# A change to a kernel

A Trainium2 kernel in raw Bass. Each change is traced through the code before it is run; then its result is given, and at the end why.

## The inputs

From the reference program:

~~~python
D_MODEL = 1024
BATCH = 1
SEQ = 256
DEPTH = 1
HEAD_DIM = 64
MIX_WIDTH = D_MODEL
ATTN_HEADS = 6
ATTN_KV_HEADS = 2
ATTN_GROUP = ATTN_HEADS // ATTN_KV_HEADS
ATTN_WIDTH = ATTN_HEADS * HEAD_DIM
ATTN_KV_WIDTH = ATTN_KV_HEADS * HEAD_DIM
WINDOW = 128
BLOCK_Q = 128
N_BUCKETS = 32
MAX_EXACT = N_BUCKETS // 2
MAX_DISTANCE = WINDOW
RWKV_HEADS = 6
RWKV_HEAD_DIM = 64
RWKV_WIDTH = RWKV_HEADS * RWKV_HEAD_DIM
D_DECAY_LORA = 32
D_AAA_LORA = 32
D_MV_LORA = 16
D_GATE_LORA = 64
RWKV_SHIFT_COLS = 3 * RWKV_WIDTH + D_DECAY_LORA + D_AAA_LORA + D_GATE_LORA
MEM_TOKENS = 256
MEM_HEADS = 4
MEM_WIDTH = MIX_WIDTH - ATTN_WIDTH - RWKV_WIDTH
IN_BASE = ATTN_WIDTH + 2 * ATTN_KV_WIDTH + RWKV_SHIFT_COLS + MEM_WIDTH
D_FF = 2816
CONV_WIDTH = 3
EPS = 1e-6
GN_EPS = 64e-5
L2_EPS = 1e-12
MOBA_HEADS = 8
MOBA_HEAD_DIM = 64
MOBA_BLOCK = 256
MOBA_TOPK = 3
MOBA_Q_CHUNK = 64
DIFF_HEADS = 4
DIFF_HEAD_DIM = 64
ATTN_Q_BLOCK = 128
ROPE_THETA = 10000.0
N_GROUPS = 4
EXPERT_TOPK = 2
def setup_inputs(seed=0):
    out = dict(first_inputs(seed))
    for name, value in second_inputs(seed + 1).items():
        if name != "x":
            out[name + "_2"] = value
    return out
def setup_inputs(seed=0):
    import zlib
    import numpy as np
    out = dict(_drawn_inputs(seed))
    spreads = {}
    factors = {'attn_q_norm': 3.748,
     'attn_k_norm': 3.945,
     'attn_sinks': 8.0,
     'rwkv_w2': 2.744,
     'rwkv_k_k': 3.917,
     'rwkv_ln_b': 7.286,
     'mem_norm_g': 5.857,
     'mem_q_norm': 8.0,
     'mem_k_norm': 8.0,
     'conv_b': 3.394,
     'b_ada_2': 3.362,
     'norm1_g_2': 8.0,
     'lambda_q1_2': 8.0,
     'lambda_k1_2': 8.0,
     'lambda_q2_2': 3.106,
     'lambda_k2_2': 7.409,
     'diff_subln_g_2': 8.0,
     'norm2_g_2': 7.447,
     'b_group_2': 8.0,
     'b_expert_2': 22.271,
     'final_g_2': 8.266}
    for name, (base, spread) in spreads.items():
        noise = np.random.default_rng([zlib.crc32(name.encode()), seed]).standard_normal(out[name].shape)
        drawn = base * np.exp(spread * noise) if base else spread * noise
        out[name] = jnp.asarray(drawn.astype(out[name].dtype))
    for name, factor in factors.items():
        out[name] = (out[name] * factor).astype(out[name].dtype)
    return out
~~~

## The kernel

This version passes the check below. Parts that the changes do not touch are left out, as marked.

~~~python
import math
import numpy as np
import concourse.bass as bass
from concourse import mybir
T = 256
D = 1024
NEG = -1.0e30
LAM0 = 0.8 - 0.6 * math.exp(-0.3 * 0)
NSLOT = 32
NE = 32
def const_layout():
    names = [("ident", 128), ("ones", 128), ("cos", 256), ("sin", 256),
# ... lines 13 to 15 left out
    at, off = {}, 0
    for n, w in names:
        at[n] = (off, w)
        off += w
    return at, off
def const_table():
    at, width = const_layout()
# ... lines 23 to 98 left out
    def wait_ge(self, sem, value):
        if self.seen.get(id(sem), 0) < value:
            self.eng.wait_ge(sem, value)
            self.seen[id(sem)] = value
def block_kernel(nc, A, out):
# ... lines 104 to 111 left out
    CL, CW = const_layout()
    CA, CT = CL["bo"][0], CL["turn"][0]
    BASE = 16512
    ctx = ExitStack()
    with ctx:
        s = {n: ctx.enter_context(nc.semaphore("s_" + n)) for n in SEMS}
        def sb(name, off, n, dt=F):
            if off + n > 53208:
                raise ValueError(name)
            return nc.alloc_sbuf_tensor_at(name, [128, n], dt, offset=BASE + 4 * off)[:, :]
        def v(ap, n):
            return ap.rearrange("p (n t) -> p n t", n=n)
# ... lines 124 to 126 left out
        psum = [psum_all[:, 512 * i:512 * i + 512] for i in range(8)]
# ... lines 128 to 130 left out
        cst = sb("cst", 24576, CA)
# ... lines 132 to 199 left out
        acc = [sb(f"acc{i}", o, 512) for i, o in enumerate((43568, 52400, 44080, 47264, 47776, 48288))]
# ... lines 201 to 220 left out
        rs3 = sb("rs3", 42144, 512)
        odr = [sb(f"odr{z}", 40096 + 1024 * z, 1024, R) for z in range(2)]
        more = [sb("w6", 36000, 4096), sb("w7", 48816, 4096), sb("w8", P1, 4096), sb("w9", 27808, 4096)]
        o_ = CL["OHB"][0]
        sgl = [cst[0:64, o_ + 256 * i:o_ + 256 * i + 256] for i in range(2)]
        hh = [cst[64:128, o_ + 256 * i:o_ + 256 * i + 256] for i in range(2)]
        gq2 = cst[:, CL["cos"][0]:CL["cos"][0] + 256]
        gt = sb("gt", 40096, 512)
# ... lines 229 to 235 stand in the diff
        tb = cst[:, o_ + 512:o_ + 648]
        turned_gs = [cst[:, o_ + 656 + 128 * i:o_ + 784 + 128 * i] for i in range(2)]
        nat, sumc, c36 = (cst[:, o_ + o:o_ + o + n] for o, n in ((912, 16), (928, 36), (964, 36)))
        shw = sb("shw", 42144, 288)
        ht3 = sb("ht3", 44704, 2048)
        ost = [sb(f"ost{i}", 44008 + 1024 * i, 1024) for i in range(2)]
        RT = sb("rout", 44008, 640)
        PwT = [sb(f"pwt{i}", 46128 + 256 * i, 256) for i in range(2)]
        xg = [sb(f"xg{i}", 46768 + 1024 * i, 1024) for i in range(2)]
        C = {n: cst[:, o:o + w] for n, (o, w) in CL.items() if o < CA}
        C.update({n: cst2[:, o - CA:o - CA + w] for n, (o, w) in CL.items() if CA <= o < CT})
# ... lines 247 to 264 left out
        for name, cnt in PARAMS:
            if not name:
                continue
            r0 = gpos[name]
            if name in ("attn_q_norm", "attn_k_norm", "mem_q_norm", "mem_k_norm"):
                for h in range(2):
                    plist.append((rows[r0 % 128:r0 % 128 + 1, 128 * (r0 // 128) + 64 * h:128 * (r0 // 128) + 64 * h + 64], A[name]))
                continue
            flat = A[name]
            if name == "conv_w":
                flat = flat.rearrange("a i (t p) -> (a i t) p", p=128)
            elif name == "rwkv_r_k":
# ... lines 277 to 295 left out
        def wcols(ap, c0, n, at=0):
# ... lines 297 to 300 left out
        w_in2, w_o2 = A["w_in_2"][0, :, :], A["w_out_2"][0, :, :]
        class Chunk:
            def __init__(self, name, parts, slot_no, before, tok):
                self.name, self.parts, self.slot_no, self.before, self.tok = name, parts, slot_no, before, tok
                self.ap = SLOTS[slot_no]
        SLOTS = slot + more
        chunks, held, counts = {}, {}, [0] * 10
        def place(name, slot_no, *parts):
            counts[slot_no] += 16 * len(parts)
            chunks[name] = Chunk(name, parts, slot_no, held.get(slot_no), (s[f"ring{slot_no}"], counts[slot_no]))
            held[slot_no] = name
# ... lines 312 to 317 left out
        for slot_no, (name, part) in [(0, (("in", 0), wcols(w_in[512:1024, :], 1664, 512, 2048))), (1, (("in", 1), wcols(w_in, 1024, 512))),
# ... lines 319 to 322 left out
            place(name, slot_no, part)
        ADA_ROWS = ((0, 3), (3, 6), (6, 8))
        def ada_rows(i, a, b):
            return lambda sl: v(sl[:, 0:512 * (b - a)], b - a), w_ada[128 * a:128 * b, 512 * i:512 * i + 512].rearrange("(k p) n -> p k n", p=128)
        ORD2 = (2, 0, 1, 3, 4, 5, 6, 7, 8, 9)
        late = [*[(("up", i), (wcols(w_up, 256 * i, 256), wcols(w_up, 2816 + 256 * i, 256, 2048))) for i in range(11)],
                *[(("down", i), (wcols(w_dn[512 * i:min(512 * i + 512, 2816), :], 0, 1024),)) for i in range(6)],
                *[(("in2", i), (wcols(w_in2, 512 * c, 512),)) for i, c in enumerate(ORD2)],
                (("pm", 0), (wcols(A["w_proj_moba_2"][0, :, :], 0, 1024),)), (("pd", 0), (wcols(A["w_proj_diff_2"][0, :, :], 0, 1024),)),
                *[(("out2", i), (wcols(w_o2, 512 * i, 512),)) for i in range(2)]]
        for i, (name, parts) in enumerate(late):
            if i == 11:
                for n in range(8, 12):
                    chunks["ada", n] = Chunk(("ada", n), [ada_rows(n, a, b) for a, b in ADA_ROWS], 1, held[1], (s["ada_w"], 48 * (n - 7)))
                    held[1] = ("ada", n)
            place(name, (2, 0, 1)[i % 3] if i < 11 else 1 if name == ("out2", 1) else 2 * (i % 2), *parts)
        EXS = (6, 8, 0, 7, 2, 1, 4, 5, 3, 9)
        def expert_parts(e):
            return [(lambda sl: v(sl, 8), A["w_gate_2"][0, e, :, :].rearrange("(p k) n -> p k n", p=128)),
# ... lines 342 to 367 stand in the diff
            w = chunks["down", c].ap[:, 0:1024 * k].rearrange("p (k n) -> p k n", k=k)
            halves += [(("down", c), w[:, :, 512 * z:512 * z + 512]) for z in range(2)] if c < 5 else [(("down", c), w)]
        for name, k in [(("in2", i), 8) for i in range(10)] + [(("pm", 0), 4), (("pd", 0), 4)] + [(("out2", i), 8) for i in range(2)]:
            n = 4096 // k
            halves += [(name, chunks[name].ap.rearrange("p (k n) -> p k n", k=k)[:, :, n // 2 * z:n // 2 * z + n // 2]) for z in range(2)]
        HALF0 = {"up": 0, "down": 22, "in2": 33, "pm": 53, "pd": 55, "out2": 57}
        def half_w(j):
            k = halves[j][1].shape[1]
            n = halves[j][1].shape[2]
            return [sp_r[j % 3][z][:, 0:k * n].rearrange("p (k n) -> p k n", k=k) for z in range(2)]
        def used(name):
            if name[0] in HALF0:
                return s["split"], 2 * (HALF0[name[0]] + 2 * name[1] + (1 if name == ("down", 5) else 2))
            if name[0] == "in":
                return {0: (s["qp"], 1), 1: (s["rp"], 3), 2: (s["qp"], 2), 3: (s["qp"], 4), 4: (s["rp"], 5)}[name[1]]
            if name[0] == "kv":
                return s["qp"], 6
            if name[0] == "ada":
                return ada_done(name[1]) if name[1] < 11 else (s["ada_sum"], 9)
            if name[0] == "out":
                return s["wo_mm"], 3 + name[1]
            if name == ("ex", 0, 0):
                return s["first"], 1
            return (s["m_dn"], name[1] + 1) if name[2] >= 2 else (s["m_gu"], name[1] + 1)
# ... lines 392 to 397 left out
        def mm(q, o, l, r, start=True, stop=True):
            return q.eng.matmul(o, l, r, start=start, stop=stop, skip_group_check=True)
        def pace(q, b, n, cols=256):
            for _ in range(n):
                mm(q, psum[b][:, 0:cols], ident, cst[:, 0:cols])
# ... lines 403 to 406 left out
        PAR = [(0, 0, 16), (0, 16, n_first), (1, 0, 128), (2, 0, n_par - 256)]
        def par_pe(q, i, b):
            r, _, n = PAR[i]
# ... lines 410 to 416 left out
        def norms_sc(q, n, src, rdy, junk):
            e = q.eng
            q.wait_ge(*rdy)
            for h in range(2):
                q.wait_ge(s["nsc"], 4 * n + h)
                e.activation(junk, src[:, h, :], ACT.Square, accum_out=nss[:, 2 * n + h:2 * n + h + 1]).then_inc(s["nsc"], 1)
        def roots_sc(q, n):
            e = q.eng
            for h in range(2):
                q.wait_ge(s["nve"], 6 * n + 2 * h + 2)
                e.activation(nss[:, 2 * n + h:2 * n + h + 1], nrr[:, 2 * n + h:2 * n + h + 1], ACT.Sqrt).then_inc(s["nsc"], 1)
        def norms_ve(q, n):
            e = q.eng
            for h in range(2):
                b = nrr[:, 2 * n + h:2 * n + h + 1]
                q.wait_ge(s["nsc"], 4 * n + h + 1)
# ... lines 433 to 435 left out
        def scaled_ve(q, n, src, dst):
            e = q.eng
            for h in range(2):
                q.wait_ge(s["nsc"], 4 * n + h + 3)
# ... lines 440 to 442 left out
        def norm_sc(q, n, src, rdy, junk, hs=(0, 1)):
            e = q.eng
            for h in hs:
                for w in rdy[h]:
                    q.wait_ge(*w)
                q.wait_ge(s["nsc"], 4 * n + 2 * h)
                e.activation(junk, src[:, h, :], ACT.Square, accum_out=nss[:, 2 * n + h:2 * n + h + 1]).then_inc(s["nsc"], 1)
                q.wait_ge(s["nve"], nve_of(n, h) + 2)
                e.activation(nss[:, 2 * n + h:2 * n + h + 1], nrr[:, 2 * n + h:2 * n + h + 1], ACT.Sqrt).then_inc(s["nsc"], 1)
        part_ss = sml(144, 4)
        def later_squares_sc(q, n, src, rdy, junk):
            q.wait_ge(s["nsc"], 4 * n + 2)
# ... lines 455 to 457 left out
            t.then_inc(s["nsc"], 1)
        def later_root_sc(q, n):
            q.wait_ge(s["nve"], nve_of(n, 1) + 2)
            q.eng.activation(nss[:, 2 * n + 1:2 * n + 2], nrr[:, 2 * n + 1:2 * n + 2], ACT.Sqrt, scale=1024.0).then_inc(s["nsc"], 1)
        def later_norm_ve(q, n, src, dst):
            e = q.eng
            a, b = nss[:, 2 * n + 1:2 * n + 2], nrr[:, 2 * n + 1:2 * n + 2]
            q.wait_ge(s["nsc"], 4 * n + 3)
# ... lines 466 to 468 left out
            q.wait_ge(s["nsc"], 4 * n + 4)
            for z in range(2):
                sl = slice(512 * z, 512 * z + 512)
                e.tensor_scalar(v(dst, 2)[:, 1, sl], src[:, 1, sl], a, None, MUL).then_inc(s["nve"], 1)
        def by_k(a):
            return a.rearrange("p (n k) -> p k n", k=8)
        def norm_ve(q, n, src, dst, after=(), hs=(0, 1), order=None):
# ... lines 476 to 478 left out
            for h in hs:
                a, b = nss[:, 2 * n + h:2 * n + h + 1], nrr[:, 2 * n + h:2 * n + h + 1]
                q.wait_ge(s["nsc"], 4 * n + 2 * h + 1)
# ... lines 482 to 484 left out
                q.wait_ge(s["nsc"], 4 * n + 2 * h + 2)
# ... lines 486 to 490 left out
        def feat_pe(q, n, src, freed, hs=(0, 1)):
# ... lines 492 to 503 left out
        def feat_ve(q, n, dst, gcol, sem, parts=None, hs=(0, 1)):
            e = q.eng
            for h in hs:
# ... lines 507 to 511 left out
                if parts is not None:
                    for k in range(0, 8, 4):
                        hi, lo = (v(p, 8)[:, k:k + 4, 128 * h:128 * h + 128] for p in parts)
                        q.wait_ge(s["nhi"], FIRST_PARTS + 4 * (n - 2) + 2 * h + k // 4 + 1)
                        e.tensor_tensor(lo, v(dst, 8)[:, k:k + 4, 128 * h:128 * h + 128], hi.bitcast(F), SUB).then_inc(s["nlo"], 1)
        def hi_sc(q, n, src, parts, sem, per, hs=(0, 1)):
            for h in hs:
                for k in range(0, 8, 4):
                    i = 2 * h + k // 4
                    sl = (slice(None), slice(k, k + 4), slice(128 * h, 128 * h + 128))
                    q.wait_ge(s[sem], per * (i + 1))
                    q.eng.activation(v(parts[0], 8)[sl], v(src, 8)[sl], ACT.Copy).then_inc(s["nhi"], 1)
# ... lines 524 to 533 left out
        W_HI = {9: 0, 4: 1, 5: 3, 6: 2, ("q", 0): 1, ("q", 1): 5, 0: 4, 1: 0}
# ... lines 535 to 540 left out
        def whole(ch, c0, r=False):
            return (slotr if r else slot)[ch.slot_no].rearrange("p (k n) -> p k n", k=8)[:, :, c0:c0 + 128]
        def w_hi_sc(q, w):
            ch, c0 = w_of(w)
            q.wait_ge(*ch.tok)
            if w in (9, ("q", 0), ("q", 1)):
                q.wait_ge(s["in_a"], 16)
# ... lines 548 to 551 left out
            if w == 0:
                q.wait_ge(s["nsc"], 6)
# ... lines 554 to 568 left out
        def split_pe(q, o, w, ks):
            ch, c0 = w_of(w)
            q.wait_ge(s["nlo"], HI_AT[w])
            hi, lo = v(w_hi[W_HI[w]], 8), whole(ch, c0, True)
# ... lines 573 to 575 left out
        def rpair_steps(q, n):
            b = n % 3
            take(q, b)
            for h, tile in enumerate(PAIRS[n]):
                c, c0 = R_AT[tile]
                ch = chunks["in", c]
                q.wait_ge(*ch.tok)
# ... lines 583 to 589 left out
        def first_pair_pe(q):
            take(q, 0)
            w = cols8(chunks["in", 0], 512)
            for z in range(2):
                q.wait_ge(*((s["in_a"], 16), chunks["in", 0].tok)[z])
# ... lines 595 to 620 left out
        QPAIRS = [(0, 1, ("in", 0), 256, 3), (2, 3, ("in", 3), 0, 1), (4, 5, ("in", 3), 256, 2), (6, 7, ("kv", 0), 0, 0)]
# ... lines 622 to 624 left out
        def qpair_pe(q, n):
            i, _, name, c0, b = QPAIRS[n]
            q.wait_ge(*chunks[name].tok)
# ... lines 628 to 639 left out
        def qpair_sc(q, n):
            i, _, _, _, b = QPAIRS[n]
# ... lines 642 to 739 left out
        def hsum_ve(q, n, b, dst, scale, eps, floor=None):
# ... lines 741 to 792 left out
        def ada_gp(q):
            e, w = q.eng, v(chunks["ada", 0].ap, 8)
            q.wait_ge(*chunks["ada", 0].tok)
# ... lines 796 to 810 left out
        def ada_ve(q, i):
            e, w = q.eng, v(chunks["ada", i].ap, 8)
            q.wait_ge(*chunks["ada", i].tok)
# ... lines 814 to 835 left out
        def ada_late_gp(q, n):
# ... lines 837 to 839 left out
            q.wait_ge(*(used(ch.before) if n == 0 else (s["ada_d"], 8 * i - 8 + ADA_ROWS[z][0])))
            q.eng.dma_start(dst(ch.ap), src).then_inc(ch.tok[0], 16)
        def ada_late_ve(q):
            for i in range(8, 12):
                ch, o = chunks["ada", i], lacc_of(i) if i > 9 else spare
                for z, (a, b) in enumerate(ADA_ROWS):
                    w = ch.parts[z][0](ch.ap)
                    q.wait_ge(ch.tok[0], ch.tok[1] - 16 * (2 - z))
# ... lines 848 to 1066 left out
        def lora_sc(q, z):
            p0, k_, dst, bn = LORA[z]
            for i in range(3):
                q.wait_ge(s["r_mm"], RN["lo", z, i])
# ... lines 1071 to 1219 left out
        def rwkv_pe(q):
# ... lines 1221 to 1259 left out
            for z, i in PAIRS64:
                sl = slot_of(0, z, i)
# ... lines 1262 to 1266 left out
            for lv in range(1, 6):
                for a in range(2):
# ... lines 1269 to 1272 left out
                    for g in range(2):
                        for i in range(3):
                            for half, k in ((LO, 2 * a + g), (HI, 2 * a + 1 - g))[::-1 if g else 1]:
                                sl = 3 * k + i
# ... lines 1277 to 1280 left out
                for a in range(2):
                    take(q, 4 + 2 * a)
                    take(q, 5 + 2 * a)
                    for g in range(2):
                        for i in range(3):
                            for y in range(2):
                                for half, k in ((LO, 2 * a + g), (HI, 2 * a + 1 - g))[::-1 if g else 1]:
                                    sl = 3 * k + i
# ... lines 1289 to 1295 left out
            for c in range(2):
# ... lines 1297 to 1300 left out
                for z, i in PAIRS64:
                    sl = slot_of(c, z, i)
# ... lines 1303 to 1320 left out
            def y_values(c, b):
                for n, (z, i) in enumerate(PAIRS64):
                    sl = slot_of(c, z, i)
                    o = 128 * i + 64 * z
                    mm(q, b[:, o:o + 64], MK[:, 256 * sl + 128:256 * sl + 256], VTv[:, c, i, 64 * z:64 * z + 64], n == 0, False)
            def y_sa(c, b):
                for z, i in PAIRS64:
                    sl = slot_of(c, z, i)
# ... lines 1329 to 1351 left out
            def rhs_values(z):
                for i in range(3):
                    sl = slot_of(1, z, i)
# ... lines 1355 to 1458 left out
        def rwkv_ve(q):
# ... lines 1460 to 1482 left out
            for c in range(2):
                for i in range(3):
                    for z in range(2):
                        sl = slot_of(c, z, i)
# ... lines 1487 to 1489 left out
                        e.copy_predicated(Mrb[:, 128 * sl:128 * sl + 128], i32(C["IU"]), b[:, 0:128]).then_inc(s["r_m"], 1)
                    yield
            for k in range(4):
                b = psum[4 + k][:, 0:384].rearrange("p (s z t) -> p s z t", s=3, z=2)
                sl = slice(3 * k, 3 * k + 3)
# ... lines 1495 to 1540 left out
        def wout_pe(q, h):
# ... lines 1542 to 1544 left out
            for c in range(2):
                w = v(chunks["out", c].ap, 8)
                q.wait_ge(*chunks["out", c].tok)
# ... lines 1548 to 1651 left out
        def split_sc(q, j, pieces=(0, 1)):
# ... lines 1653 to 1655 left out
            q.wait_ge(*chunks[name].tok)
            q.wait_ge(*(half_done(j - 3) if j > 2 else (s["npe"], 12) if j == 2 else (s["r_n"], 8)))
            for z in pieces:
                ks = ksplit(j)[z]
                q.eng.activation(half_w(j)[0][:, ks, :], src[:, ks, :], ACT.Copy).then_inc(s["hi"], 1)
        def split_ve(q, j, pieces=(0, 1)):
# ... lines 1662 to 1664 left out
            for z in pieces:
                ks = ksplit(j)[z]
                q.wait_ge(s["hi"], 2 * j + z + 1)
                q.eng.tensor_tensor(w[1][:, ks, :], src[:, ks, :], w[0][:, ks, :].bitcast(F), SUB).then_inc(s["split"], 1)
# ... lines 1669 to 1680 left out
        def fshift_ve(q, n, dst, gcol, shift, parts=None, hs=(0, 1), between=None):
            for h in hs:
                for z in range(2):
# ... lines 1684 to 1692 left out
                    if parts is not None:
                        hi, lo = (v(p, 8)[:, 4 * z:4 * z + 4, 128 * h:128 * h + 128] for p in parts)
                        q.wait_ge(s["nhi"], FIRST_PARTS + 4 * (n - 2) + i + 1)
                        q.eng.tensor_tensor(lo, v(dst, 8)[:, 4 * z:4 * z + 4, 128 * h:128 * h + 128], hi.bitcast(F), SUB).then_inc(s["nlo"], 1)
        def fshift_sc(q, n, dst, gcol, shift, parts=None, hs=(0, 1)):
            for h in hs:
                for z in range(2):
# ... lines 1700 to 1708 left out
                    if parts is not None:
                        q.wait_ge(s["fs_a" if z else "fs_v"], 2 * (n - 3) + h + 1)
                        q.eng.activation(v(parts[0], 8)[:, 4 * z:4 * z + 4, 128 * h:128 * h + 128], o, ACT.Copy).then_inc(s["nhi"], 1)
# ... lines 1712 to 1715 left out
        def up_pe(q):
            for j in range(22):
                q.wait_ge(s["split"], 2 * j + 2)
# ... lines 1719 to 1759 left out
        def down_pe(q, between):
# ... lines 1761 to 1768 left out
            for c in range(4):
                q.wait_ge(s["a_lo"], 2 * c + 2)
                for z in range(2):
                    q.wait_ge(s["split"], 2 * (22 + 2 * c + z) + 2)
# ... lines 1773 to 1775 left out
            for h in range(2):
                for z in range(2):
                    q.wait_ge(s["split"], 2 * (30 + z) + 2)
# ... lines 1779 to 1783 left out
                q.wait_ge(s["split"], 2 * 32 + 2)
# ... lines 1785 to 1853 left out
        def proj2_pe(q):
            for g in PIECES:
# ... lines 1856 to 1861 left out
                if h < 20:
                    j, b = 33 + h, psum[p_bank(h)]
                    if part < 2:
                        q.wait_ge(s["split"], 2 * j + 1 + part)
# ... lines 1866 to 1961 left out
        def proj2_ve(q, late_ada):
# ... lines 1963 to 1965 left out
            for g in PIECES:
# ... lines 1967 to 1977 left out
                if u is not None and UNITS2[u][0] == "moba":
                    kind, pr, blk, nk, w, P = unit2_of(u)
                    sl = (slice(None), pr, slice(128 * blk, 128 * blk + 128))
                    q.wait_ge(s["t_c"], u + 1)
                    e.tensor_tensor(omv[1][sl], psum[4][:, 0:128], omv[0][sl].bitcast(F), SUB).then_inc(s["t_l"], 1)
# ... lines 1983 to 2026 left out
        def merge_pe(q, z, src, ns=range(0, 8, 2)):
            for n in ns:
                j = 53 + 2 * z + n // 4
                q.wait_ge(s["split"], 2 * j + 2)
# ... lines 2031 to 2096 left out
        def out2_pe(q):
            for h in range(2):
                take(q, OB[h])
            for z in range(2):
                q.wait_ge(s["split"], 2 * (57 + z) + 2)
# ... lines 2102 to 2105 left out
            for h in range(2):
                free[OB[h]] = [(s["x_mix"], 2 * h + 1)]
                take(q, OB[2 + h])
                for z in range(2):
                    q.wait_ge(s["split"], 2 * (59 + z) + 2)
# ... lines 2111 to 2137 left out
                    e.tensor_tensor(o, o, gt[:, 0:w], ADD).then_inc(s["x_mix"], 1)
        w36v = v(w36, 8)
        rw = Count()
        def router_gp(q):
            e = q.eng
            q.wait_ge(s["od_sq"], 2)
            e.dma_start(w36v[:, :, 0:4], A["w_group_2"][0, :, :].rearrange("(k p) n -> p k n", p=128)).then_inc(s["rt"], 16)
            e.dma_start(w36v[:, :, 4:36], A["w_expert_2"][0, :, :].rearrange("(k p) n -> p k n", p=128)).then_inc(s["rt"], 16)
            e.dma_start(b36[0:1, 0:4], A["b_group_2"]).then_inc(s["rt"], 16)
# ... lines 2147 to 2153 stand in the diff
            o = ro[0]
            ro[0] += 2 * n
            return v(RT[:, o:o + 2 * n], 2)
        mxg, ohg, ktg, kmg, nmg, eeg, gw = rget(1), rget(4), rget(4), rget(1), rget(1), rget(4), rget(1)
        em, of = rget(32), rget(4)
        mx1, oh1, kt1, km1, nm1, ee1, zz1 = rget(1), rget(32), rget(32), rget(1), rget(1), rget(32), rget(1)
        mx2, oh2, kt2, km2, tot = rget(1), rget(32), rget(32), rget(1), rget(1)
        Aa, Ww, rk = (v(RK[:, 64 * i:64 * i + 64], 2) for i in range(3))
        em2 = rget(32)
        lgv = rget(36)
        lgp = v(psum[7][:, 64:136], 2)
        NAT, WGT, C36, HT67, LG = 2, 7, 8, 9, 11
        def nat_ve(q):
            q.wait_ge(s["rt"], 80)
            q.wait_ge(s["md"], 2)
            for z, src in enumerate((mods[:, 8:16], modc[:, 16:24])):
                q.eng.tensor_tensor(v(turned_gs[z], 16), v(tb[:, 0:128], 16), bc(src.unsqueeze(1), [128, 16, 8]), MUL).then_inc(s["rt_v"], rw.up())
        def nat_pe(q):
            q.wait_ge(s["rt_v"], NAT)
# ... lines 2173 to 2175 left out
            t.then_inc(s["rt_mm"], 1)
            free[6] = [(s["rt_v"], NAT + 1)]
        def weights36_ve(q):
            e, sv, tv = q.eng, s["rt_v"], v(shw, 8)
            q.wait_ge(s["rt_mm"], 1)
# ... lines 2181 to 2188 left out
        def c36_pe(q):
            q.wait_ge(s["rt_v"], WGT)
            mm(q, take(q, 7)[:, 0:36], ones, sumc).then_inc(s["rt_mm"], 1)
            free[7] = [(s["rt_v"], C36)]
        def c36_ve(q):
            q.wait_ge(s["rt_mm"], 2)
            q.eng.tensor_copy(c36, psum[7][:, 0:36]).then_inc(s["rt_v"], rw.up())
        PARTS = [(0, range(0, 4), 4, 2), (1, range(0, 4), 0, 4), (0, range(4, 8), 6, 6), (1, range(4, 6), 1, 8), (1, range(6, 8), 2, 10)]
        def part_of(n):
            h, ks, b, _ = PARTS[n]
# ... lines 2199 to 2212 left out
        def part_ve(q):
            dst, src = part_of(4)
            q.wait_ge(s["npe"], 21)
            q.eng.tensor_copy(dst, src).then_inc(s["rt_v"], rw.up())
        def logits_pe(q, h, ks):
            take(q, 7)
            for k in ks:
                q.wait_ge(*((s["rt_x"], (1, 3)[k // 4]) if h == 0 else (s["rt_x"], 2) if k < 4 else (s["rt_x"], 4) if k < 6 else (s["rt_v"], HT67)))
                t = mm(q, lgp[:, h, :], v(ht3, 8)[:, k, 128 * h:128 * h + 128], w36v[:, k, :], k == 0, k == 7)
            return t
        def rms_ve(q, h):
            e = q.eng
            a, b = nss[:, 8 + h:9 + h], nrr[:, 8 + h:9 + h]
            q.wait_ge(s["nsc"], 17 + 2 * h)
# ... lines 2227 to 2229 left out
        def x2_ve(q):
            q.wait_ge(s["nsc"], 18)
            q.eng.tensor_scalar(v(X2[:, 0:1024], 8), by_k(x[:, 0, :]), nss[:, 8:9], None, MUL).then_inc(s["nve"], 1)
        def x2_sc(q):
            q.wait_ge(s["nsc"], 20)
            q.wait_ge(s["o2_mm"], 5)
            q.eng.activation(v(X2[:, 1024:2048], 8), by_k(x[:, 1, :]), ACT.Copy, scale=nss[:, 9:10]).then_inc(s["nsc"], 1)
        def logits_ve(q):
            e = q.eng
            q.wait_ge(s["rt_mm"], 3)
            q.wait_ge(s["nsc"], 20)
            q.wait_ge(s["rt_v"], C36)
            for h in range(2):
                e.scalar_tensor_tensor(out=lgv[:, h, :], in0=lgp[:, h, :], scalar=nss[:, 8 + h:9 + h], in1=c36, op0=MUL, op1=ADD).then_inc(s["rt_v"], rw.up())
        def router_pe(q):
# ... lines 2245 to 2247 left out
            logits_pe(q, 1, range(4, 8)).then_inc(s["rt_mm"], 1)
# ... lines 2249 to 2252 left out
            t.then_inc(s["rt_mm"], 1)
# ... lines 2254 to 2257 left out
            mm(q, b[:, 32:64], ones, Aa[:, 0, :], False, True).then_inc(s["rt_mm"], 1)
            c = take(q, 6)
            mm(q, c[:, 0:32], ones, Aa[:, 0, :], True, False)
            mm(q, c[:, 0:32], ones, Aa[:, 1, :], False, True).then_inc(s["rt_mm"], 1)
# ... lines 2262 to 2276 left out
        def router_ve(q):
# ... lines 2278 to 2294 left out
            q.wait_ge(s["rt_mm"], 5)
# ... lines 2296 to 2299 left out
        def most_ve(q):
            q.wait_ge(s["rt_mm"], 6)
# ... lines 2302 to 2319 left out
        def router_sc(q):
            e = q.eng
            for n, (src, mx, nm, ee, zz) in enumerate(((lgv[:, :, 0:4], mxg, nmg, eeg, gw), (em, mx1, nm1, ee1, zz1))):
                q.wait_ge(s["rt_v"], LG + 7 + n)
# ... lines 2324 to 2328 left out
        xgv = [v(g, 8) for g in xg]
# ... lines 2330 to 2333 left out
        for e_ in range(NE):
            if e_ % 4 == 0:
                ORDER.append(("w", e_ // 4))
# ... lines 2337 to 2340 left out
        ROT = {k: 4 + n % 4 for n, k in enumerate(ORDER)}
        GK = (0, 4, 1, 5, 2, 6, 3, 7)
        def moe_sp(q, table):
            for e_ in range(NE):
                for z in range(3):
                    ch = table["ex", e_, z]
                    if ch.before is not None:
                        q.wait_ge(*ch.before)
                    for dst, src in ch.parts:
                        q.eng.dma_start(dst(ch.ap), src).then_inc(ch.tok[0], 16)
        def moe_pe(q, table, first):
            fr = {b: list(free[b]) if first else [] for b in range(8)}
# ... lines 2353 to 2356 left out
            def gather(n):
# ... lines 2358 to 2360 left out
                q.wait_ge(s["m_P"], m + 1)
                q.wait_ge(s["nsc"], 21)
# ... lines 2363 to 2365 left out
                fr[b] = [(s["m_xg_v" if n % 2 else "m_xg_a"], n // 2 + 1)]
            def weights(m):
                b = ROT["w", m]
                q.wait_ge(s["m_pw_v"], m + 1)
                bank(b)
                for i in range(2):
                    t = q.eng.transpose(psum[b][:, 128 * i:128 * i + 128], Pw[:, 128 * i:128 * i + 128], ident)
                t.then_inc(s["m_pw_t"], 1)
                fr[b] = [(s["m_pw"], m + 1)]
# ... lines 2375 to 2386 stand in the diff
                q.wait_ge(*cu.tok)
# ... lines 2388 to 2395 stand in the diff
                        down_products(0)
                t.then_inc(s["m_gu"], 1)
                fr[b] = [(s["m_hh"], e_ + 1)]
            def first_gate_up():
                for z in range(2):
                    ch, o = table["ex", 0, z], bank(4 + 2 * z)
                    q.wait_ge(*ch.tok)
                    for k in range(4):
                        q.wait_ge(s["m_xg_a"], k + 1)
                        q.wait_ge(s["m_xg_v"], k + 1)
                        for j in range(4):
                            kj = 4 * (j // 2) + k
                            w = v(ch.ap, 8)[:, kj, :].rearrange("p (n z c) -> p z n c", z=2, c=2)[:, j % 2, :, :]
                            t = mm(q, o[32 * j:32 * j + 32, 0:256], xgv[0][:, kj, 0:32], w, k == 0, k == 3)
                    t.then_inc(s["m_gu" if z else "first"], 1)
                fr[4] = fr[6] = [(s["m_hh"], 1)]
            def down_turn(e_):
                i = e_ % 2
                q.wait_ge(s["m_hh"], e_ + 1)
                bank(6)
                for c in range(2):
                    t = q.eng.transpose(psum[6][:, 64 * c:64 * c + 64], hh[i].rearrange("p (n c) -> p c n", c=2)[:, c, :], ident[64:128, 64:128])
                t.then_inc(s["m_tr"], 1)
                fr[6] = [(s["m_ht"], e_ + 1)]
            def down_products(e_):
# ... lines 2421 to 2428 stand in the diff
                    q.wait_ge(*cd[f * len(cd) // 4].tok)
                    o = 64 * (f % 2) + 32 * (f // 2)
                    for j in range(4):
                        t = mm(q, psum[7][32 * j:32 * j + 32, 0:256], hts[i][:, o:o + 32], wd[f][:, 256 * j:256 * j + 256], f == 0, f == 3)
                t.then_inc(s["m_dn"], 1)
                fr[7] = [(s["m_os"], 4 * e_ + 4 if e_ < NE - 2 else 4 * NE - 7)]
            def down(e_):
                down_turn(e_)
                down_products(e_)
            def gain():
                q.wait_ge(s["gb"], 96)
                for z in range(2):
                    o = bank(6 - z)
                    for n in range(4):
                        r = 4 * z + n
                        t = mm(q, o[:, 128 * n:128 * n + 128], bc(ident[0:8, r:r + 1], [8, 128]), gf8[0:8, :])
# ... lines 2445 to 2465 left out
            def combine4(i):
                q.wait_ge(s["m_pw"], 9)
                q.wait_ge(s["m_os"], 4 * NE - 7 + i)
# ... lines 2469 to 2505 left out
        def moe_sc(q, first):
            e = q.eng
            def gather(n):
# ... lines 2509 to 2512 left out
                if n >= 16:
                    q.wait_ge(s["m_gu"], 4 * (n // 8) - 4)
                e.activation(xgv[n // 8 % 2][:, k, :], psum[ROT["g", n]][:, 0:128], ACT.Identity, scale=mods[:, 8 + k:9 + k],
                             bias=modc[:, 16 + k:17 + k]).then_inc(s["m_xg_a"], 1)
            def gate_up(e_):
                i = e_ % 2
                q.wait_ge(s["m_gu"], e_ + 1)
                q.wait_ge(s["m_hh"], 1 if first and e_ == 1 else e_ - 1)
                e.activation(sgl[i], psum[4 + e_ % 2][0:64, 0:256], ACT.Silu).then_inc(s["m_sg"], 1)
            def first_gate_up():
# ... lines 2523 to 2526 left out
                q.wait_ge(s["m_gu"], 1)
# ... lines 2528 to 2538 left out
            for e_ in range(NE - 3):
# ... lines 2540 to 2549 left out
                if e_ == NE - 4:
                    q.wait_ge(s["m_pw_t"], 9)
                    q.wait_ge(s["m_gu"], 28)
# ... lines 2553 to 2556 left out
            if first:
                q.wait_ge(s["first"], 6)
                for z in range(2):
                    e.activation(gf[:, 512 * z:512 * z + 512], psum[6 - z], ACT.Copy).then_inc(s["first"], 1)
# ... lines 2561 to 2564 left out
            q.wait_ge(s["m_ht"], NE)
            e.activation(sml(116, 1), ones[:, 0:1], ACT.Sqrt)
        def moe_ve(q, first):
# ... lines 2568 to 2574 left out
            def places(m):
                q.wait_ge(s["m_pw_v"], m - 1)
                q.wait_ge(s["m_g_mm"], 8 * m - 8)
                e.tensor_tensor(Pv[m % 2], bc(rk[:, :, 4 * m:4 * m + 4].unsqueeze(3), [128, 2, 4, 32]),
                                bc(C["iota"].unsqueeze(1).unsqueeze(1), [128, 2, 4, 32]), EQ).then_inc(s["m_P"], 1)
            def weights(m):
                q.wait_ge(s["m_P"], m + 1)
# ... lines 2582 to 2587 left out
            def gather(n):
# ... lines 2589 to 2592 left out
                if n >= 16:
                    q.wait_ge(s["m_gu"], 4 * (n // 8) - 4)
                e.tensor_scalar(xgv[n // 8 % 2][:, k, :], psum[ROT["g", n]][:, 0:128], mods[:, 8 + k:9 + k], modc[:, 16 + k:17 + k], MUL, ADD).then_inc(s["m_xg_v"], 1)
# ... lines 2596 to 2602 left out
                e.tensor_tensor(sgl[0], psum[4][0:64, 0:256], sgl[0], ADD).then_inc(s["first"], 1)
                q.wait_ge(s["first"], 4)
                e.tensor_tensor(sgl[1], psum[6][0:64, 0:256], sgl[1], ADD).then_inc(s["first"], 1)
# ... lines 2606 to 2615 left out
            def output(e_):
                g, r = e_ // 4, 32 * (e_ % 4)
                q.wait_ge(s["m_dn"], e_ + 1)
                if e_ > NE - 3:
                    q.wait_ge(s["m_gu"], 28)
                    e.tensor_tensor(ost4[e_ - NE + 2], psum[7][:, 0:256], gq2, MUL).then_inc(s["m_os"], 1)
# ... lines 2622 to 2663 left out
        def rounds(q, body, me, last=None):
# ... lines 2665 to 2667 left out
            with eng.If(n > NSLOT):
# ... lines 2669 to 2683 left out
                if last is not None:
# ... lines 2685 to 2694 left out
        def final_ve(q, again_=0):
            e = q.eng
            for i in range(2):
# ... lines 2698 to 2704 left out
                e.scalar_tensor_tensor(out=x[:, i, :], in0=half_banks(i), scalar=fr_[:, i:i + 1], in1=gf, op0=MUL, op1=MUL).then_inc(s["f_v"], 1)
        block = ctx.enter_context(nc.Block())
        @block.sync
        def _(e):
            q = Queue(e)
            e.dma_start(x, A["x"].rearrange("a (b p) d -> p (a b) d", p=128)).then_inc(s["x_io"], 16)
            e.dma_start(ident, A["consts"][:, 0:128]).then_inc(s["cst"], 16)
            in_a, in_a_src = wcols(w_in[0:512, :], 1664, 512)
            e.dma_start(in_a(chunks["in", 0].ap), in_a_src).then_inc(s["in_a"], 16)
            for ch in chunks.values():
                if ch.name == ("in", 1):
                    for d, src in plist1[N_ACT:]:
                        e.dma_start(d, src).then_inc(s["par1"], 16)
                if ch.name == ("in", 2):
                    e.dma_start(v(Xm, 2), A["mem"].rearrange("a (b p) d -> p (a b) d", p=128)).then_inc(s["mem"], 16)
                    e.dma_start(cst[:, 128:CA], A["consts"][:, 128:CA]).then_inc(s["cst2"], 16)
                    e.dma_start(cst2, A["consts"][:, CA:CT]).then_inc(s["cst2"], 16)
# ... lines 2722 to 2745 stand in the diff
                elif ch.slot_no == 8:
                    q.wait_ge(*half_done(52))
                elif ch.slot_no == 9:
                    q.wait_ge(s["ada"], 6)
                    q.wait_ge(s["x_mix"], 10)
                    q.wait_ge(s["rt_mm"], 4)
                    q.wait_ge(s["nsc"], 21)
                elif ch.slot_no == 7:
                    q.wait_ge(s["mg_mm"], 4)
                    q.wait_ge(s["od_lo"], 4)
                if ch.slot_no == 6:
                    for w in ALL2 if ch.name[0] == "ex" else [(s["r_n"], 8), (s["a1_c"], NA)]:
                        q.wait_ge(*w)
                for dst, src in ch.parts:
                    e.dma_start(dst(ch.ap), src).then_inc(ch.tok[0], 16)
# ... lines 2761 to 2767 left out
        def _(e):
# ... lines 2769 to 2844 left out
        def _(e):
# ... lines 2846 to 2931 left out
        def _(e):
# ... lines 2933 to 2938 left out
            q.wait_ge(*chunks["in", 1].tok)
# ... lines 2940 to 2943 left out
            e.dma_start(gb[0], bc(A["b_ada_2"][:, 2048:3072], [128, 1024])).then_inc(s["gb"], 16)
            for j in range(4):
                e.dma_start(gq[32 * j:32 * j + 32, :], bc(A["b_ada_2"][:, 5120 + 256 * j:5376 + 256 * j], [32, 256])).then_inc(s["gb"], 16)
# ... lines 2947 to 2965 left out
        def _(e):
# ... lines 2967 to 2970 left out
            q.wait_ge(s["cst"], 16)
# ... lines 2972 to 2974 left out
            q.wait_ge(s["nsc"], 1)
            pace(q, 4, 3, 128)
            q.wait_ge(s["nsc"], 2)
# ... lines 2978 to 3055 left out
~~~

## The check

Each version is built for the chip and then run in the instruction-level simulator with its race detector on. The run must end, and the outputs must be finite and agree with the reference within bounds. A version can fail by a data race, a semaphore race, a deadlock, NaN or inf, wrong values, a read of memory that it has not written, or a refusal by the build. The simulator fills memory that was never written with NaN and refuses most reads of bytes that still belong to an earlier tile.

## Change 1, to the kernel above

~~~diff
--- before.py
+++ after.py
@@ -229,7 +229,7 @@
         hts = [sb(f"hts{i}", 40096 + 128 * i, 128) for i in range(2)]
         Pw = sb("pw", 40352, 256)
         junk3 = sb("junk3", 40608, 1024)
-        gf8, gf, gf_ = sb("gf8", 46640, 128), sb("gf", 27808, 1024), sb("wx", 40608, 1024)
+        gf8, gf = sb("gf8", 46640, 128), sb("gf", 40608, 1024)
         X2 = sb("x2", 41632, 2048)
         w36, b36 = (cst[:, CL["sin"][0] + o:CL["sin"][0] + o + n] for o, n in ((0, 288), (288, 40)))
         Pl = [sb("pl0", 43680, 256), sb("pl1", 52912, 256)]
@@ -342,26 +342,30 @@
                     (lambda sl: v(sl, 8), A["w_up_2"][0, e, :, :].rearrange("(p k) n -> p k n", p=128)),
                     (lambda sl: sl, A["w_down_2"][0, e, :, :].rearrange("(p c) n -> p (c n)", c=4))]
         order = [(e_, z) for e_ in range(NE - 2) for z in range(3)] + [(NE - 2, 0), (NE - 2, 1), (NE - 1, 0), (NE - 1, 1), (NE - 2, 2)]
-        extra = [gf_[:, 0:512], gf_[:, 512:1024], cst[:, CL["sin"][0]:CL["sin"][0] + 512], cst[:, o_ + 512:o_ + 1024]]
-        def three_up():
-            src = A["w_up_2"][0, 3, :, :].rearrange("(p k) n -> p (k n)", p=128)
-            place(("ex", 3, 1), EXS[0], (lambda sl: gf_, src[:, 0:1024]), (lambda sl: extra[2], src[:, 1024:1536]),
-                  (lambda sl: extra[3], src[:, 1536:2048]), (lambda sl: sl[:, 0:2048], src[:, 2048:4096]))
-        def three_down():
-            src = A["w_down_2"][0, 3, :, :].rearrange("(p c) n -> p (c n)", c=4)
-            place(("ex", 3, 2), EXS[1], (lambda sl: SLOTS[EXS[0]][:, 2048:4096], src[:, 0:2048]), (lambda sl: sl[:, 0:2048], src[:, 2048:4096]))
-            held[EXS[0]] = ("ex", 3, 2)
+        RUNS = [(40608, 1024), (45032, 1024), (24576 + o_ + 512, 512), (26880, 512), (24576 + CL["sin"][0], 640), (46384, 384)]
+        runs = [sb(f"run{i}", o, n) for i, (o, n) in enumerate(RUNS)]
+        def run_parts():
+            src, at = A["w_up_2"][0, 3, :, :].rearrange("(p k) n -> p (k n)", p=128), 0
+            for dst, (o, n) in zip(runs, RUNS):
+                yield (lambda sl, dst=dst: dst), src[:, at:at + n]
+                at += n
+        def run_columns(a, b):
+            got, at = [], 0
+            for run, (o, n) in zip(runs, RUNS):
+                lo, hi = max(a, at), min(b, at + n)
+                if lo < hi:
+                    got.append(run[:, lo - at:hi - at])
+                at += n
+            return got
         for n, (e_, z) in enumerate(order):
             if (e_, z) == (3, 1):
-                three_up()
-            elif (e_, z) == (3, 2):
-                three_down()
+                chunks["ex", 3, 1] = Chunk(("ex", 3, 1), list(run_parts()), 0, None, (s["in_a"], 16 + 16 * len(RUNS)))
             else:
-                place(("ex", e_, z), EXS[n % 10], expert_parts(e_)[z])
+                place(("ex", e_, z), EXS[(n if n < 10 else n - 1) % 10], expert_parts(e_)[z])
         def last_rows(z):
             return (lambda sl: sl[:, 0:2048]), A["w_down_2"][0, NE - 1, 256 * z:256 * z + 256, :].rearrange("(p c) n -> p (c n)", c=2)
         for z in range(2):
-            place(("ex", NE - 1, 2 + z), EXS[(len(order) + z) % 10], last_rows(z))
+            place(("ex", NE - 1, 2 + z), EXS[(len(order) - 1 + z) % 10], last_rows(z))
         halves = [(("up", c), chunks["up", c].ap[:, 2048 * z:2048 * z + 2048].rearrange("p (k n) -> p k n", k=8)) for c in range(11) for z in range(2)]
         for c in range(6):
             k = 4 if c < 5 else 2
@@ -2147,7 +2151,7 @@
             e.dma_start(b36[0:1, 4:36], A["b_expert_2"]).then_inc(s["rt"], 16)
             q.wait_ge(s["od_mm"], 4)
             e.dma_start(tb, A["consts"][:, CT:CW]).then_inc(s["rt"], 16)
-            q.wait_ge(s["rt_mm"], 3)
+            q.wait_ge(s["m_gu"], 4)
             e.dma_start(gf8[0:8, :], A["final_g_2"].rearrange("(a d) -> a d", a=8)).then_inc(s["gb"], 16)
         ro = [0]
         def rget(n):
@@ -2375,12 +2379,14 @@
             def gate_up(e_):
                 b = 4 + e_ % 2
                 cg, cu = table["ex", e_, 0], table["ex", e_, 1]
-                wg, wu = ([w[:, k, :] for k in range(8)] for w in (v(cg.ap, 8), v(cu.ap, 8)))
+                wg, wu = ([[w[:, k, :]] for k in range(8)] for w in (v(cg.ap, 8), v(cu.ap, 8)))
                 if first and e_ == 3:
-                    wu = extra + wu[0:4]
+                    wu = [run_columns(512 * k, 512 * k + 512) for k in range(8)]
                 split = ("ex", e_, 3) in table
                 def columns(w, k, z):
-                    return w[k][:, 256 * z:256 * z + 256] if split else w[k].rearrange("p (n z c) -> p z n c", z=2, c=2)[:, z, :, :]
+                    if split:
+                        return [w[k][0][:, 256 * z:256 * z + 256]]
+                    return [a.rearrange("p (n z c) -> p z n c", z=2, c=2)[:, z, :, :] for a in w[k]]
                 q.wait_ge(s["m_xg_v"], 4 * (e_ // 4) + 4)
                 q.wait_ge(s["m_xg_a"], 4 * (e_ // 4) + 4)
                 q.wait_ge(*cg.tok)
@@ -2388,8 +2394,11 @@
                 bank(b)
                 for k in range(8):
                     for j in range(4):
-                        t = mm(q, psum[b][32 * j:32 * j + 32, 0:256], xgv[e_ // 4 % 2][:, k, 32 * (e_ % 4):32 * (e_ % 4) + 32],
-                               columns(wg if j < 2 else wu, k, j % 2), k == 0, k == 7)
+                        at = 0
+                        for w in columns(wg if j < 2 else wu, k, j % 2):
+                            n = 256 if split else 2 * w.shape[1]
+                            t = mm(q, psum[b][32 * j:32 * j + 32, at:at + n], xgv[e_ // 4 % 2][:, k, 32 * (e_ % 4):32 * (e_ % 4) + 32], w, k == 0, k == 7)
+                            at += n
                     if first and e_ == 1 and k == 3:
                         down_turn(0)
                     if first and e_ == 1 and k == 4:
@@ -2421,8 +2430,6 @@
                 i = e_ % 2
                 cd = [table["ex", e_, 2 + z] for z in range(2 if ("ex", e_, 3) in table else 1)]
                 wd = [v(d.ap, 4)[:, f, :] for d in cd for f in range(4 // len(cd))]
-                if first and e_ == 3:
-                    wd = [v(SLOTS[EXS[0]], 4)[:, 2, :], v(SLOTS[EXS[0]], 4)[:, 3, :], wd[0], wd[1]]
                 q.wait_ge(s["m_ht"], e_ + 1)
                 bank(7)
                 for f in range(4):
@@ -2722,24 +2729,10 @@
                 if ch.name in ADA_LATE:
                     continue
                 if ch.name == ("ex", 3, 1):
-                    q.wait_ge(*chunks["ex", 0, 0].tok)
-                    q.wait_ge(s["m_P"], 1)
-                    q.wait_ge(s["nsc"], 21)
-                    for dst, src in ch.parts[0:3]:
-                        e.dma_start(dst(ch.ap), src).then_inc(ch.tok[0], 16)
-                    q.wait_ge(*used(ch.before))
-                    dst, src = ch.parts[3]
-                    e.dma_start(dst(ch.ap), src).then_inc(ch.tok[0], 16)
-                    continue
-                if ch.name == ("ex", 3, 2):
-                    q.wait_ge(*chunks["ex", 0, 1].tok)
-                    dst, src = ch.parts[0]
-                    e.dma_start(dst(ch.ap), src).then_inc(ch.tok[0], 16)
-                    q.wait_ge(*used(ch.before))
-                    dst, src = ch.parts[1]
-                    e.dma_start(dst(ch.ap), src).then_inc(ch.tok[0], 16)
-                    continue
-                if ch.before is not None:
+                    q.wait_ge(s["nsc"], 20)
+                    q.wait_ge(s["rt_v"], LG)
+                    q.wait_ge(s["rt_mm"], 5)
+                elif ch.before is not None:
                     q.wait_ge(*used(ch.before))
                 elif ch.slot_no in (3, 4, 5):
                     q.wait_ge(s["o2_mm"], {4: 2, 5: 4, 3: 5}[ch.slot_no])
~~~

### Trace

1. The hunks in order.
- `gf` moves from offset 27808 to 40608. `gf_` goes, and `gf8` stays at 46640..46768.
- `extra`, `three_up` and `three_down` go. Six `runs` now hold the up weights of expert 3, with token `(s["in_a"], 16 + 16 * len(RUNS))`. Every later expert chunk shifts by one slot index, and so do the two `last_rows`.
- The `gf8` load on the Pool queue waits `m_gu` 4 instead of `rt_mm` 3.
- `gate_up` takes lists of pieces, so one k may use several matmuls into bank 4 or 5.
- `down_products` loses its expert 3 case.
- On SP, chunk (3,1) waits `nsc` 20, `rt_v` LG and `rt_mm` 5. The special (3,2) branch goes.

2. Sizes and indices. The RUNS widths are 1024+1024+512+512+640+384 = 4096, which equals 8 × 512. k=0,1 lie in run 0, k=2,3 in run 1, k=4 in run 2, k=5 in run 3 and k=6 in run 4 [0:512]. k=7 takes run 4 [512:640] and run 5 [0:384]. In `run_columns(3584, 4096)`, run 4 starts at 3072, giving 512:640, and run 5 starts at 3712, giving 0:384. The default `dst=dst` binds each destination, and `at` is evaluated as the generator advances, so the sources match.

3. Matmul pieces. A 512-wide piece rearranged by `(n z c)` has n=128, so `2 * w.shape[1]` = 256. The two k=7 pieces have n=32 and n=96, writing 64 and 192 columns at 0 and 64, in total 256. Does a second piece clear the first? The Trainium skill's PSUM page says that a start clears the whole bank on the written quadrant. Start is set only at k=0, where expert 3 has one piece per j, and each j has its own 32-partition quadrant. At k=7 both pieces accumulate on bits already set. In the split case `n` is 256 and the list has one piece. This closes.

4. Slots. `order` has 30·3+5 = 95 entries. n=9 is (3,0), in slot EXS[9]=9. n=10 is (3,1), outside the rings. n=11 is (3,2), with index 10%10=0, so slot 6. Its `before` is ("ex",0,0), and `used` gives `first` 1, which is the gate matmul of expert 0. A middle one: n=12 is (4,0), index 1, slot 8, before ("ex",0,1), wait `m_gu` 1. The last: n=94 is index 93%10=3, and `last_rows` use 94%10=4 and 95%10=5, with no repeat. `down_products(3)` now reads an ordinary slot 6 chunk under its own token, so dropping the special `wd` is consistent.

5. Is the old `gf` position still usable, and is the move needed? Slot 9 now holds index 89, which is n=90, (30,0). That gate weight is live until `gate_up(30)`, so leaving `gf` at 27808 would have been exposed. It moved to 40608, which is run 0. Run 0 is read by `gate_up(3)`. ACT writes `gf` after its loop over NE-3 experts and after `first` 6, set by `gain` on PE. `gain` waits `gb` 96, whose last 16 come from the `gf8` DMA behind `m_gu` 4, so the run 0 reads are over. `junk3` shares these bytes. Its printed neighbours do not show a late use, and whether the final norm writes it stands in lines left out.

6. `gf8` against run 5. Run 5 is 46384..46768, covering `gf8`. `m_gu` rises once each for experts 0, 1, 2 and 3, so 4 means that the last matmul of `gate_up(3)` has completed. PE matmuls complete in program order, as the Trainium skill's TensorE page states, so the DMA cannot overwrite live weights. Could this wait block? `gb` is 16+64 before `gf8` and 96 after. `gain` is the printed wait for 96. What the Pool queue does after `router_gp` is left out, and no printed wait closes a cycle.

7. Who holds the run bytes before the DMA?
- Run 0, 40608..41632: `junk3` squares and the tails of `odr`. `nsc` 20 follows both squares (17 and 19) and the roots. `odr` belongs to the merge before x is mixed.
- Run 1, 45032..46056: `ht3` is 44704..46752, read by `logits_pe`, which ends at `rt_mm` 3. RT ends at 44648.
- Run 2, o_+512..1024: `tb`, `turned_gs`, `nat`, `sumc` and `c36`. The last printed reader is `logits_ve`, whose two increments follow HT67=9 and give 10 and 11=LG. The wait on LG covers both halves.
- Run 4 starts at `sin`: `w36` and `b36`. `rt_mm` 3 covers the logits, and `rt_v` LG covers the weights chain. The former 512 columns grew by 128 into constants whose names are left out.
- Run 3, 26880..27392: it starts where `cst` ends, and its earlier owner stands in lines left out. Increments of `rt_mm` run nat 1, c36 2, logits 3, then 4, and 5 at `mm(q, b[:, 32:64], ones, Aa[:, 0, :], False, True)`. The printed products behind 6 use only `ones`. The wait on 5 thus covers the earlier products of that group.

8. The removed waits were `m_P` 1 and `nsc` 21. `nsc` 21 is `x2_sc`, reading x and writing `X2` at 41632..43680, outside the runs. `m_P` 1 is `places(0)`, reading `rk` and `C["iota"]`. Is `iota` inside a run? `places(m)` reads it in every group, and its offset is left out, so this cannot be decided from the printed lines.

9. Later owners of run bytes.
- `ost[1]` is exactly 45032..46056. With g = e_//4, the first output to the second tile would be expert 4, behind `m_dn` 5. Those matmuls need `m_ht` 5 and so `gate_up(4)`, issued after `gate_up(3)`. How `output` picks its tile is partly left out.
- `PwT[1]` is 46384..46640, inside run 5. `PwT[0]` ends at 46384 and is clear. ORDER puts `("w", 1)` at e_=4, so its transpose should follow `gate_up(3)` on PE, and its evacuation needs `m_pw_t` 2. The exact PE loop is left out.
- `xg[0]` starts at 46768, where run 5 ends. `Pw` ends at 40608, where run 0 starts.

10. Semaphore `in_a`. The first SP load brings 16, and waits on 16 are in `w_hi_sc` and `first_pair_pe`. The new six DMAs are issued only after `nsc` 20 and `rt_mm` 5, long after those waits passed and the first load landed. They bring the count to 112. PE's `q.wait_ge(*cu.tok)` needs the full 112, so partial completions among six DMAs cannot meet it. This closes.

11. SP order. (3,1) follows (3,0) in slot 9, which already waits `rt_mm` 4 and `nsc` 21. The added needs are `rt_v` 11 and `rt_mm` 5, produced by the router before any MoE matmul, and independent of chunks behind (3,1). The next chunk waits `first` 1, which needs only expert 0's gate weights, issued earlier. No cycle appears. `ch.slot_no` 0 matches neither the `elif` chain nor the slot 6 test.

12. Weighing. No printed line yields a fault. The riskiest new access is the DMA into run 4 over constants; the printed closing line is `q.wait_ge(s["rt_mm"], 5)` together with LG. What remains is unseen: the constants' offsets, the earlier owner of run 3, a late `junk3`, and the table for further rounds. The forecast is a pass, and the leading alternative is wrong values or a race on one of those shared bytes.

Verdict before the run: it passes the check (chance of passing: 76 in 100).

### Result

The version passed the check. It also gave the right result on a Trainium2 chip.

## Why change 1 passed

A near version read memory that it had not written, or went out of bounds:

~~~text
RuntimeError: Attempt to read data for sbuf tensor run0_0_9354 (id: 167) accessed memory that's potentially conflicting with
  - run0_204 (line 121, 
~~~

From that version to this one:

~~~diff
--- before.py
+++ after.py
@@ -344,16 +344,16 @@
         order = [(e_, z) for e_ in range(NE - 2) for z in range(3)] + [(NE - 2, 0), (NE - 2, 1), (NE - 1, 0), (NE - 1, 1), (NE - 2, 2)]
         RUNS = [(40608, 1024), (45032, 1024), (24576 + o_ + 512, 512), (26880, 512), (24576 + CL["sin"][0], 640), (46384, 384)]
+        runs = [sb(f"run{i}", o, n) for i, (o, n) in enumerate(RUNS)]
         def run_parts():
             src, at = A["w_up_2"][0, 3, :, :].rearrange("(p k) n -> p (k n)", p=128), 0
-            for i, (o, n) in enumerate(RUNS):
-                dst = sb(f"run{i}", o, n)
+            for dst, (o, n) in zip(runs, RUNS):
                 yield (lambda sl, dst=dst: dst), src[:, at:at + n]
                 at += n
         def run_columns(a, b):
             got, at = [], 0
-            for i, (o, n) in enumerate(RUNS):
+            for run, (o, n) in zip(runs, RUNS):
                 lo, hi = max(a, at), min(b, at + n)
                 if lo < hi:
-                    got.append(sb(f"run{i}_{a}", o + lo - at, hi - lo))
+                    got.append(run[:, lo - at:hi - at])
                 at += n
             return got
~~~

The easiest place to break is the name under which the up weights of expert 3 are read. `runs = [sb(f"run{i}", o, n) for i, (o, n) in enumerate(RUNS)]` makes each of the six tensors once. `run_parts` hands those to the DMA as `dst`, and `run_columns` gives the matmul `run[:, lo - at:hi - at]`, a slice of the same tensor. Writer and reader therefore share one owner of the bytes.

The near version wrote to `dst = sb(f"run{i}", o, n)` and read through a fresh `sb(f"run{i}_{a}", o + lo - at, hi - lo)`. The address was right: for i=0 and a=0 it is 40608, 512 wide, inside run 0. The message names the read of `run0_0_9354` against `run0_204`; by their stems, `run0_0` and `run0`, these are that new tensor and the one the DMA filled. The rule comes from the check and the message: most reads of bytes that still belong to an earlier tile are refused, and this one was.

The near version was not run on a chip; its matmuls would address the same bytes, so harm there is unlikely. The token, 16 + 96 = 112 on `in_a`, orders the read after the load in the final version.

`gf` and `gf8` may reuse run bytes under other names because each is written under its own name before it is read.

The trace in hindsight. Step 2 came nearest the deciding point, but it checked widths, sources and `dst=dst`. No step asked whether reader and writer use the same tensor, which the near version shows to be decisive; the reasons are thus partial.

Step 7 is false in "the tails of `odr`": run 0, 40608..41632, covers the last 512 columns of `odr[0]` and the first 512 of `odr[1]`. Step 8 is false in "The removed waits were `m_P` 1 and `nsc` 21": two chunk tokens and the `used(ch.before)` wait of (3,1) went too, while (3,2) now meets its `used(ch.before)` in the ordinary branch.

Steps 5, 7, 8 and 9 rested partly on left-out lines. The pass settles the late `junk3`, constants and `PwT[1]` doubts for the executed path. Whether further rounds ran is not printed.

To carry over. When a change loads weights into scattered pieces of reused SBUF through `alloc_sbuf_tensor_at`, check that the reader slices the very tensor that the DMA wrote, since most reads through a second tensor at the same address, of bytes written only through the first, are refused by the simulator.
